# A change to a kernel

A Trainium2 kernel in Tile. Each change is traced through the code before it is run; then its result is given, and at the end why.

## The inputs

From the reference program:

~~~python
D_MODEL = 2048
BATCH = 1
SEQ = 256
DEPTH = 2
N_MIXERS = 4
HEAD_DIM = 128
N_SB_HEADS = D_MODEL // HEAD_DIM
N_FOX_HEADS = D_MODEL // HEAD_DIM
SWA_HEAD_DIM = 64
N_SWA_HEADS = D_MODEL // SWA_HEAD_DIM
N_SWA_KV_HEADS = N_SWA_HEADS // 8
WINDOW = 128
MLA_HEADS = D_MODEL // 128
Q_LORA = D_MODEL // 4
KV_LORA = D_MODEL // 8
QK_NOPE = 128
QK_ROPE = 64
V_HEAD = 128
ROPE_THETA = 10000.0
MEM_LEN = 256
MEM_HEADS = 4
MEM_HEAD_DIM = 128
D_FF = ((8 * D_MODEL // 3 + 255) // 256) * 256
CONV_WIDTH = 3
NUM_BUCKETS = 32
MAX_DISTANCE = 128
Q_BLOCK = 128
EPS = 1e-6
SB_W = N_SB_HEADS * HEAD_DIM
FOX_W = N_FOX_HEADS * HEAD_DIM
SWA_W = N_SWA_HEADS * SWA_HEAD_DIM
SWA_KV_W = N_SWA_KV_HEADS * SWA_HEAD_DIM
MLA_W = MLA_HEADS * V_HEAD
MEM_W = MEM_HEADS * MEM_HEAD_DIM
kernel_name = 'hybrid_interleaved_sb_fox_swa_mla'
~~~

The reference program's inputs, by name, type and shape:

~~~text
x: float32 [1, 256, 2048]
mem: float32 [1, 256, 2048]
positions: int32 [1, 256]
rel_bias: float32 [32, 32]
attn_norm: float32 [2, 2048]
mem_norm: float32 [2, 2048]
w_mem_kv: float32 [2, 2048, 1024]
ffn_norm: float32 [2, 2048]
ffn_w_up: float32 [2, 2048, 11264]
ffn_conv_w: float32 [2, 3, 11264]
ffn_conv_b: float32 [2, 11264]
ffn_w_down: float32 [2, 5632, 2048]
final_norm: float32 [2048]
sb_w_in: float32 [1, 2048, 6656]
sb_w_out: float32 [1, 2560, 2048]
fox_w_in: float32 [1, 2048, 6672]
fox_b_f: float32 [1, 16]
fox_w_out: float32 [1, 2560, 2048]
swa_w_in: float32 [0, 2048, 3072]
swa_sinks: float32 [0, 32]
swa_w_out: float32 [0, 2560, 2048]
mla_w_in: float32 [0, 2048, 1344]
mla_q_norm: float32 [0, 512]
mla_w_uq: float32 [0, 512, 3072]
mla_kv_norm: float32 [0, 256]
mla_w_ukv: float32 [0, 256, 4096]
mla_w_out: float32 [0, 2560, 2048]
~~~

## The kernel

This version passes the check below. Parts that the changes do not touch are left out, as marked.

~~~python
from contextlib import ExitStack
import concourse.bass as bass
import concourse.tile as tile
from concourse import mybir
from concourse._compat import with_exitstack
F32 = mybir.dt.float32
F32R = mybir.dt.float32r
BF16 = mybir.dt.bfloat16
AF = mybir.ActivationFunctionType
ALU = mybir.AluOpType
AX = mybir.AxisListType
P = 128
T = 256
HD = 128
MH = 4
EPS = 1e-6
SCALE = HD ** -0.5
NEG = -1e30
CW = 1024
SPARE = 7
AHEAD = 2
SHIFT = 16
RAW = 7
def thirds(nf):
    a = (nf + 2) // 3
    b = (nf - a + 1) // 2
    return [a, b, nf - a - b]
class Nothing:
    def __getattr__(self, name):
        return self
    def __call__(self, *args, **kwargs):
        return self
    def __getitem__(self, key):
        return self
class Ordered:
    def __init__(self, tc, engine):
        self.tc, self.engine, self.last = tc, engine, None
    def __getattr__(self, name):
        op = getattr(self.engine, name)
        def issue(*args, **kwargs):
            r = op(*args, **kwargs)
            if self.last is not None:
                self.tc.add_manual_dep(r.ins, self.last,
                                       mybir.DependencyInfo(mybir.DependencyClass.NoSync,
                                                            mybir.DependencyReason.DATA), reason="order")
            self.last = r.ins.name
            return r
        return issue
class Late:
    def __init__(self, trunk, items, lo, hi):
        self.trunk, self.items, self.lo, self.hi = trunk, items, lo, hi
    def __len__(self):
        return self.hi - self.lo
    def __iter__(self):
        for i in range(self.lo, self.hi):
            self.trunk.need(self.items, i + 1)
            yield self.items[i]
class Trunk:
    def __init__(self, ctx, tc, a, out, chunks):
        self.a, self.out = a, out
        self.KT = a["xT"].shape[1]
        self.NH = a["wq0"].shape[0]
        self.NF = a["wg0"].shape[0]
        self.chunks, self.moving, self.dry = (*chunks, False) if chunks is not None else ([], set(), True)
        if self.dry:
            no = Nothing()
            self.sp = self.act = self.dve = self.pool = self.pe = no
            self.cp = self.rawp = self.wp = self.padp = self.bigp = self.slots = no
            self.pairp = self.vp = self.sm = self.rp = self.acc = self.zp = self.misc = no
        else:
            nc = tc.nc
            self.sp, self.act, self.dve, self.pool, self.pe = (
                Ordered(tc, e) for e in (nc.sync, nc.scalar, nc.vector, nc.gpsimd, nc.tensor))
            pool = lambda n, b, **k: ctx.enter_context(tc.tile_pool(name=n, bufs=b, **k))
            psum = dict(space=bass.MemoryType.PSUM)
            self.padp = pool("pad", 1)
            self.bigp = pool("big", 1)
            self.wp = pool("w", 1)
            self.slots = pool("slots", MH + max(self.NH, self.KT) + SPARE)
            self.vp = pool("v", 1)
            self.pairp = pool("pair", 3)
            self.rawp = pool("raw", RAW)
            self.cp = pool("const", 1)
            self.sm = pool("small", 2)
            self.rp = pool("rp", 2)
            self.acc = pool("acc", 4, **psum)
# ... lines 87 to 90 left out
        self.chunk = self.loaded = self.copied = 0
        self.raws, self.ws, self.subs = {}, {}, []
    def nm(self, s):
        self.n += 1
        return f"{s}_{self.n}"
    def slot(self, dt=F32R, n=2 * T):
        return self.slots.tile([P, 2 * T], dt, tag="slot", name=self.nm("s"))[:, :n]
    def pair(self, dt=F32):
        return self.pairp.tile([P, 2, 384], dt, tag="pair", name=self.nm("p"))
    def small(self, tag, shape):
        return self.sm.tile(shape, F32, tag=tag, name=self.nm(tag))
    def acc_bank(self):
        return self.acc.tile([P, 2 * T], F32, tag="acc", name=self.nm("acc"))
    def misc_bank(self):
        return self.misc.tile([P, 2 * T], F32, tag="misc", name=self.nm("misc"))
    def pair_bank(self):
        return self.zp.tile([P, 2, 2 * T], F32, tag="zp", name=self.nm("zp"))
    def load(self, name, shape):
        t = self.cp.tile(shape, F32, tag=name, name=name)
        self.act.dma_start(t, self.a[name])
        return t
    def filled(self, name, value, n=P):
        t = self.cp.tile([P, n], F32, tag=name, name=name)
        self.pool.memset(t, value)
        return t
    def triangle(self, name, dt, op, inside, outside, cm, step, blocks=(0,)):
        n = (blocks[-1] + 1) * P
        t = self.slot(F32, n)
        self.pool.memset(t, inside)
        for b in blocks:
            d = t[:, b * P:(b + 1) * P]
            self.pool.affine_select(out=d, in_=d, compare_op=op, fill=outside, base=0, pattern=[[step, P]],
                                    channel_multiplier=cm)
        r = self.cp.tile([P, n], dt, tag=name, name=name)
        self.dve.tensor_copy(r, t)
        return r
    def consts(self):
        self.gains = self.load("gains", [P, 7, self.KT])
        self.mhalf = self.filled("mhalf", -0.5, 2)
        warm = self.small("ms", [P, 2])
        self.act.copy(warm, self.mhalf)
        self.ones = self.filled("ones", 1.0)
        self.ident = self.filled("ident", 0.0)
        self.pool.affine_select(out=self.ident, in_=self.ident, compare_op=ALU.not_equal, fill=1.0, base=0,
                                pattern=[[-1, P]], channel_multiplier=1)
    def late_consts(self):
        cp = self.cp
        self.cw = self.load("convw", [P, 2, 3, 2 * self.NF])
        self.cb = self.load("convb", [P, 2, 2 * self.NF])
        self.bf = self.load("bf", [P, P])
        self.identb = cp.tile([P, P], BF16, tag="identb", name="identb")
        self.dve.tensor_copy(self.identb, self.ident)
        self.negones = cp.tile([P, P], F32R, tag="negones", name="negones")
        self.dve.tensor_scalar(out=self.negones, in0=self.ones, scalar1=-1.0, scalar2=None, op0=ALU.mult)
        yield
        self.negL = self.triangle("negL", F32R, ALU.is_ge, -1.0, 0.0, 1, -1)
        yield
        self.mcausal = self.triangle("mcausal", BF16, ALU.is_ge, 0.0, NEG, 1, -1, (0, 1))
        yield
        self.U = self.triangle("U", F32, ALU.is_ge, 1.0, 0.0, -1, 1)
        self.fsum = cp.tile([P, P], F32, tag="fsum", name="fsum")
        self.pool.memset(self.fsum, 0.0)
        for r in range(0, 6 * self.NH, self.NH):
            for i in range(2):
                d = self.fsum[:, r:r + self.NH]
                self.pool.affine_select(out=d, in_=d, compare_op=ALU.not_equal, fill=1.0, base=-i * self.NH,
                                        pattern=[[-1, self.NH]], channel_multiplier=1)
        yield 3
        heads, self.gate_rows = [], []
        for i, name in enumerate(("queries", "keys")):
            t = cp.tile([P, self.NH], F32, tag=name, name=name)
            self.pool.memset(t, 0.0)
            for b in (0, 32, 64):
                self.pool.affine_select(out=t, in_=t, compare_op=ALU.not_equal, fill=1.0, base=-b - i * self.NH,
                                        pattern=[[-1, self.NH]], channel_multiplier=1)
            heads.append(t)
        yield 2
        for t, name in zip(heads, ("in_queries", "in_keys")):
            r = cp.tile([P, 1], F32, tag=name, name=name)
            self.dve.tensor_reduce(out=r, in_=t, axis=AX.X, op=ALU.add)
            self.gate_rows.append(r)
        self.head_rows = cp.tile([P, self.NH], F32, tag="head_rows", name="head_rows")
        self.dve.tensor_tensor(out=self.head_rows, in0=heads[0], in1=heads[1], op=ALU.add)
    def spawn(self, gen, delay=-1):
        self.bg.append([0, gen])
        if delay < 0:
            self.step(self.bg[-1])
        else:
            self.bg[-1][0] = delay
    def step(self, job):
        try:
            job[0] += next(job[1]) or 0
        except StopIteration:
            self.bg.remove(job)
    def tick(self):
        for job in list(self.bg):
            if job[0] > 0:
                job[0] -= 1
            else:
                self.step(job)
        for sub in self.subs:
            sub()
        self.subs = []
    def need(self, res, n):
        while len(res) < n:
            self.tick()
    def drain(self):
        while self.bg:
            self.tick()
    def load_chunk(self, i, pieces=1):
        src = self.chunks[i]
        n = src.shape[-1]
        raw = self.rawp.tile([P, CW], F32, tag="raw", name=self.nm("raw"))[:, :n]
        for j in range(pieces):
            s = slice(j * n // pieces, (j + 1) * n // pieces)
            self.sp.dma_start(raw[:, s], src[:, s])
        self.raws[i] = raw
    def weight(self, name, i):
        return self.wp.tile([P, CW + (SHIFT if name == "wl" else 0)], F32R, tag=f"{name}{i % (AHEAD + 1)}",
                            name=self.nm(name))
    def shift(self, i):
        return 0 if i in self.moving else SHIFT
    def split_pieces(self, i, pieces):
        raw = self.raws.pop(i)
        n = raw.shape[-1]
        wh, wl = self.weight("wh", i)[:, :n], self.weight("wl", i)[:, self.shift(i):self.shift(i) + n]
        self.ws[i] = (wh, wl)
        for j in range(pieces):
            s = slice(j * n // pieces, (j + 1) * n // pieces)
            self.act.copy(wh[:, s], raw[:, s])
            yield lambda s=s: self.dve.tensor_tensor(out=wl[:, s], in0=raw[:, s], in1=wh[:, s].bitcast(F32),
                                                     op=ALU.subtract)
    def split_chunk(self, i):
        self.subs.extend(self.split_pieces(i, 1))
    def stream(self, src, moving=False):
        if self.dry:
            if moving:
                self.moving.add(len(self.chunks))
            self.chunks.append(src)
            return Nothing(), Nothing()
        i = self.chunk
        self.chunk += 1
        last = len(self.chunks)
        last_load = min(i + AHEAD + RAW, self.loaded + 2, last)
        while self.loaded < last_load:
            self.load_chunk(self.loaded)
            self.loaded += 1
        while self.copied < min(i + AHEAD + 1, last):
            self.split_chunk(self.copied)
            self.copied += 1
        return self.ws.pop(i)
    def mm(self, out, l, r, start=False, stop=False):
        self.pe.matmul(out, l, r, start=start, stop=stop, skip_group_check=True)
    def mm3(self, out, lh, ll, rh, rl, start, stop):
        self.mm(out, lh, rh, start, False)
        self.mm(out, lh, rl, False, False)
        self.mm(out, ll, rh, False, stop)
    def colmm(self, ps, w, c0, acts, start, stop):
        wh, wl = w
        for i, x in enumerate(acts):
            s = slice((c0 + i) * P, (c0 + i + 1) * P)
            last = stop and i == len(acts) - 1
            self.mm(ps, wh[:, s], x, start and i == 0, last)
            self.mm(ps[:, :T], wl[:, s], x[:, :T], False, last)
            if i % 4 == 3 or i == len(acts) - 1:
                self.tick()
    def col_job(self, src, acts):
        per = CW // P
        for c in range(0, len(acts), per):
            part = acts[c:c + per]
            w = self.stream(src[:, c * P:(c + len(part)) * P])
            if c == 0:
                ps = self.acc_bank()
            self.colmm(ps, w, 0, part, c == 0, c + per >= len(acts))
        return ps
    def row_job(self, src, acts, before=None):
        nch = src.shape[0]
        for c in range(nch):
            wh, wl = self.stream(src[c], True)
            if before:
                before(c + 2)
            if c == 0:
                pss = [self.acc_bank() for _ in range(2)]
            for i in range(2):
                x = acts[2 * c + i]
                s = slice(i * 512, (i + 1) * 512)
                first, last = c == i == 0, c == nch - 1 and i == 1
                if before:
                    for j, (at, w) in enumerate(((0, wh), (T, wh), (0, wl))):
                        for b in range(2):
                            self.mm(pss[b], x[:, at + b * P:at + (b + 1) * P], w[:, s], first and j == 0,
                                    last and j == 2)
                else:
                    for b in range(2):
                        self.mm3(pss[b], x[:, b * P:(b + 1) * P], x[:, T + b * P:T + (b + 1) * P],
                                 wh[:, s], wl[:, s], first, last)
                self.tick()
        return pss
    def high(self, dst, src):
        self.act.copy(dst, src)
    def low(self, dst, src, high):
        self.dve.tensor_tensor(out=dst, in0=src, in1=high.bitcast(F32), op=ALU.subtract)
    def gain_high(self, dst, x, g):
        self.act.activation(dst[:, :T], x, AF.Copy, scale=g)
    def gain_low(self, dst, x, g):
        self.dve.scalar_tensor_tensor(out=dst[:, T:], in0=x, scalar=g, in1=dst[:, :T].bitcast(F32),
                                      op0=ALU.mult, op1=ALU.subtract)
    def new_ssq(self):
        return [self.rp.tile([P, T], F32, tag="ssq", name=self.nm("ssq"), bufs=1)]
    def square(self, ssq, x, k):
        sq = ssq[0] if k == 0 else self.slot(F32, T)
        self.act.activation(sq, x, AF.Square)
        return sq
    def add_square(self, ssq, sq, k):
        if k > 0:
            self.pool.tensor_tensor(out=ssq[0], in0=ssq[0], in1=sq, op=ALU.add)
        if k == self.KT - 1:
            ssq.append(None)
    def row_squares(self, name, ssq, lead):
        n = self.KT * P // 512
        part = self.small("part", [P, 2, n])
        pieces = [(b, q) for b in range(2) for q in range(n)]
        raws = []
        for j in range(len(pieces) + lead):
            if j < len(pieces):
                b, q = pieces[j]
                raws.append(self.slot(F32))
                self.sp.dma_start(raws[-1], self.a[name][b][:, q * 512:(q + 1) * 512])
            if j >= lead:
                b, q = pieces[j - lead]
                raw = raws[j - lead]
                self.act.activation(raw, raw, AF.Square, accum_out=part[:, b, q:q + 1])
            if j < len(pieces) + lead - 1:
                yield
        total = self.small("total", [P, 2])
        self.dve.tensor_reduce(out=total, in_=part, axis=AX.X, op=ALU.add)
        ssq.append(total)
    def rnorm(self, ssq, res, scaled=False, rows=False):
        while len(ssq) < (1 if rows else 2):
            yield
        if rows:
            sums = ssq[0]
        else:
            if ssq[1] is None:
                yield 1
            ps = self.misc_bank()
            parts = [sq for sq in ssq if sq is not None]
            for i, sq in enumerate(parts):
                for b in range(2):
                    self.mm(ps[:, b:b + 1], sq[:, b * P:(b + 1) * P], self.ones[:, 0:1], i == b == 0,
                            i == len(parts) - 1)
            yield
            sums = ps[:, 0:2]
        ms = self.small("ms", [P, 2])
        self.dve.tensor_scalar(out=ms, in0=sums, scalar1=1.0 / (self.KT * P), scalar2=EPS,
                               op0=ALU.mult, op1=ALU.add)
        rcol = self.small("rcol", [P, 2])
        self.pool.tensor_tensor(out=rcol, in0=ms, in1=self.mhalf, op=ALU.pow)
        yield
        if res is not None:
            res.append(rcol)
            yield
        self.rB_ps = ps = self.misc_bank()
        for b in range(2):
            self.mm(ps[:, b * P:(b + 1) * P], rcol[:, b:b + 1].to_broadcast([P, P]), self.ident, b == 0, True)
        yield
        rB = self.rp.tile([P, T], F32, tag="rB", name=self.nm("rB"))
        self.act.copy(rB, ps[:, :T])
        got = [rB]
        if scaled:
            rBs = self.rp.tile([P, T], F32, tag="rBs", name=self.nm("rBs"), bufs=1)
            self.dve.tensor_scalar(out=rBs, in0=rB, scalar1=SCALE, scalar2=None, op0=ALU.mult)
            got.append(rBs)
        res.extend(got)
    def halves(self, ps, rB):
        t = self.slot(F32, T)
        self.act.copy(t, ps[:, T:])
        self.dve.tensor_tensor(out=t, in0=ps[:, :T], in1=t, op=ALU.add)
        self.dve.tensor_tensor(out=t, in0=t, in1=rB, op=ALU.mult)
        return t
    def scaled_split(self, dst, ps, res, i):
        while len(res) <= i:
            yield
        t = self.halves(ps, res[i])
        yield
        self.high(dst[:, :T], t)
        yield
        self.low(dst[:, T:], t, dst[:, :T])
    def row_split(self, dst, pss, res):
        while not res:
            yield
        rcol = res[0]
        for b in range(2):
            s = rcol[:, b:b + 1]
            self.act.activation(dst[:, b, 0], pss[b], AF.Copy, scale=s)
            yield
            self.dve.scalar_tensor_tensor(out=dst[:, b, 1], in0=pss[b], scalar=s, in1=dst[:, b, 0].bitcast(F32),
                                          op0=ALU.mult, op1=ALU.subtract)
    def tri_values(self, v, hs, a_h, a_l, os_):
        ps = self.misc_bank()
        for i in range(2):
            q = ps[:, i * T:(i + 1) * T]
            h, l = a_h[:, i], a_l[:, i]
            self.mm3(q, v[:, 0, 0, hs[i]], v[:, 0, 1, hs[i]], h[:, :T], l[:, :T], i == 0, True)
            self.mm3(q[:, P:], v[:, 1, 0, hs[i]], v[:, 1, 1, hs[i]], h[:, T:], l[:, T:], False, True)
        yield from self.outputs(ps, os_)
    def outputs(self, ps, os_):
        yield
        for i, o in enumerate(os_):
            self.high(o[:, :T], ps[:, i * T:(i + 1) * T])
        yield
        for i, o in enumerate(os_):
            self.low(o[:, T:], ps[:, i * T:(i + 1) * T], o[:, :T])
    def strict(self, t):
        for b in (0, 2):
            d = t[:, :, b * P:(b + 1) * P]
            self.pool.affine_select(out=d, in_=d, compare_op=ALU.is_gt, fill=0.0, base=0,
                                    pattern=[[0, 2], [1, P]], channel_multiplier=-1)
    def sb_pair(self, qs, ks, v, hs, os_):
        z = self.pair_bank()
        for i in range(2):
            q, k = qs[i], ks[i]
            self.mm3(z[:, i, :T], k[:, :P], k[:, T:T + P], q[:, :T], q[:, T:], True, True)
            self.mm3(z[:, i, T:384], k[:, P:T], k[:, T + P:], q[:, P:T], q[:, T + P:], False, True)
        zz = z[:, :, :384]
        yield
        sp = self.pair()
        self.act.activation(sp, zz, AF.Abs)
        yield
        self.act.activation(sp, sp, AF.Exp, scale=-1.0)
        yield
        self.act.activation(sp, sp, AF.Ln, bias=1.0)
        yield
        self.dve.scalar_tensor_tensor(out=sp, in0=zz, scalar=0.0, in1=sp, op0=ALU.max, op1=ALU.add)
        yield
        self.strict(sp)
        yield
        sh, sl = self.pair(F32R), self.pair(F32R)
        self.high(sh, sp)
        yield
        self.low(sl, sp, sh)
        yield 1
        for i in range(2):
            for s in (sh[:, i], sl[:, i]):
                self.mm(z[:, i, :384], self.negL, s, stop=True)
                self.mm(z[:, i, P:T], self.negones, s[:, T:], stop=True)
        yield
        w = self.pair()
        self.act.activation(w, zz, AF.Exp)
        yield
        self.strict(w)
# ... lines 442 to 446 left out
        yield
        yield from self.tri_values(v, hs, ah, al, os_)
    def softmax(self, s, w, parts):
        n = len(parts)
        nmx, den, rec = (self.small(t, [P, 4]) for t in ("nmx", "den", "rec"))
        for i, (h, c) in enumerate(parts):
            self.dve.tensor_reduce(out=nmx[:, i:i + 1], in_=s[:, h, c], axis=AX.X, op=ALU.max, negate=True)
        yield
        for i, (h, c) in enumerate(parts):
            self.act.activation(w[h][:, c], s[:, h, c], AF.Exp, bias=nmx[:, i:i + 1], accum_out=den[:, i:i + 1])
        yield
        self.dve.reciprocal(rec[:, :n], den[:, :n])
        for i, (h, c) in enumerate(parts):
            self.dve.tensor_scalar(out=w[h][:, c], in0=w[h][:, c], scalar1=rec[:, i:i + 1], scalar2=None,
                                   op0=ALU.mult)
        yield 1
    def fox_gates(self, xg, res):
        KT, NH = self.KT, self.NH
        n = KT * NH
        raw = self.slot(F32, n).rearrange("p (k h) -> p k h", h=NH)
        self.sp.dma_start(raw, self.a["wf"])
        while len(res) < 3:
            yield
        rcol = res[0]
        W = 2 * NH
        wfs = []
        for k in range(0, KT, 4):
            wf = self.slot()
            parts = wf.rearrange("p (k r a h) -> p k r a h", k=4, a=2, h=NH)
            src = raw[:, k:k + 4].unsqueeze(2).to_broadcast([P, 4, P // W, NH])
# ... lines 477 to 481 left out
        ps = self.misc_bank()
# ... lines 483 to 489 left out
        ps = self.misc_bank()
# ... lines 491 to 508 left out
        ps = self.misc_bank()
# ... lines 510 to 513 left out
        c, rest = self.slot(F32, T), self.slot(F32, T)
        self.act.copy(c, ps[:, :T])
        yield
        hi, mid = self.slot(BF16, T), self.slot(BF16, T)
        c3 = self.slot(BF16, T)
        self.dve.tensor_copy(hi, c)
        self.dve.tensor_tensor(out=rest, in0=c, in1=hi, op=ALU.subtract)
# ... lines 521 to 526 left out
        queries, keys = self.gate_rows
        neg = self.small("neg", [P, 1])
        self.dve.tensor_scalar(out=neg, in0=queries, scalar1=-1.0, scalar2=None, op0=ALU.mult)
        ck, cq = (self.cp.tile([P, T], BF16, tag=n, name=n) for n in ("ck", "cq"))
        self.dve.tensor_scalar(out=ck, in0=c3, scalar1=keys[:, 0:1], scalar2=queries[:, 0:1],
                               op0=ALU.mult, op1=ALU.add)
        self.dve.tensor_scalar(out=cq, in0=c3, scalar1=neg[:, 0:1], scalar2=keys[:, 0:1],
                               op0=ALU.mult, op1=ALU.add)
        self.gates = [ck, cq]
    def fox_pair(self, qs, ks, v, hs, os_, h0):
        while not self.gates:
            yield
        ck, cq = self.gates
        ch = self.slot(BF16).rearrange("p (i q) -> p i q", i=2)
        for i in range(2):
            self.dve.tensor_scalar(out=ch[:, i], in0=cq, scalar1=self.head_rows[:, h0 + i:h0 + i + 1], scalar2=None,
                                   op0=ALU.mult)
        yield
        s = self.pair_bank()
        q0, q1, d = slice(0, P), slice(P, T), slice(T, 384)
        for i in range(2):
            q, k, z = qs[i], ks[i], s[:, i]
            self.mm3(z[:, :T], q[:, q1], q[:, T + P:], k[:, :T], k[:, T:], True, True)
            self.mm3(z[:, d], q[:, q0], q[:, T:T + P], k[:, q0], k[:, T:T + P], False, True)
            self.mm(z[:, :T], ch[:, i, q1], ck, stop=True)
            self.mm(z[:, d], ch[:, i, q0], ck[:, q0], stop=True)
            self.mm(z[:, P:384], self.identb, self.mcausal, stop=True)
        yield
        w = self.pair()
        yield from self.softmax(s, [w[:, i] for i in range(2)],
                                [(i, c) for i in range(2) for c in (slice(0, T), d)])
        pt = self.pair_bank()
# ... lines 559 to 566 left out
        yield
        yield from self.tri_values(v, hs, ph, pl, os_)
    def mem_pair(self, qs, h0, os_):
        s = self.pair_bank()
        for i in range(2):
            q, k = qs[i], self.memk[h0 + i]
            for b in range(2):
                self.mm3(s[:, i, b * T:(b + 1) * T], q[:, b * P:(b + 1) * P], q[:, T + b * P:T + (b + 1) * P],
                         k[:, :T], k[:, T:], b == 0, True)
        yield
        w = [self.slot(F32) for _ in range(2)]
        yield from self.softmax(s, w, [(i, slice(b * T, (b + 1) * T)) for i in range(2) for b in range(2)])
        pt = self.pair_bank()
        for i in range(2):
# ... lines 581 to 584 left out
        yield
        ph, pl = [self.slot() for _ in range(2)], [self.slot() for _ in range(2)]
        for i in range(2):
            self.high(ph[i], pt[:, i])
# ... lines 589 to 591 left out
        yield
        ps = self.misc_bank()
        for i in range(2):
            hs = slice((h0 + i) * HD, (h0 + i + 1) * HD)
            for m in range(2):
                mt = slice(m * T, (m + 1) * T)
                self.mm3(ps[:, i * T:(i + 1) * T], self.memv[:, m, 0, hs], self.memv[:, m, 1, hs],
                         ph[i][:, mt], pl[i][:, mt], i == m == 0, m == 1)
        yield from self.outputs(ps, os_)
    def then(self, gen, done, items):
        yield from gen
        done.extend(items)
    def mem_load(self, l, xm):
        KT = self.KT
        raws = {}
        for k in range(0, KT + 4, 2):
            if k < KT:
                raws[k] = self.slot(F32)
                self.sp.dma_start(raws[k], self.a["memT"][:, k:k + 2, :].rearrange("p a t -> p (a t)"))
            if k < 4:
                yield 3
                continue
            for j in range(2):
                m = k - 4 + j
                src = raws[k - 4][:, j * T:(j + 1) * T]
                g = self.gains[:, 2 + l, m:m + 1]
                t = self.slot()
                self.gain_high(t, src, g)
                yield
                self.gain_low(t, src, g)
                xm.append(t)
            if l == 0:
                yield
    def mem_norm(self, ssq):
        res = []
        yield from self.rnorm(ssq, res, rows=True)
        self.mrcol = self.cp.tile([P, 2], F32, tag="mrcol", name="mrcol")
        self.mrB = self.cp.tile([P, T], F32, tag="mrB", name="mrB")
        yield
        self.dve.tensor_copy(self.mrcol, res[0])
        self.dve.tensor_copy(self.mrB, res[1])
        self.mres.extend([self.mrcol, self.mrB])
    def mem_kv(self, l, xm):
        a = self.a
        self.need(xm, self.KT)
        self.memk = []
        for h in range(MH):
            ps = self.col_job(a[f"wmk{l}"][h], xm)
            t = self.bigp.tile([P, 2 * T], F32R, tag=f"memk{h}", name=self.nm("memk"))
            self.spawn(self.scaled_split(t, ps, self.mres, 1))
            self.memk.append(t)
        pss = self.row_job(a[f"wmv{l}"], xm)
        self.memv = self.bigp.tile([P, 2, 2, 512], F32R, tag="memv", name=self.nm("memv"))
        self.spawn(self.row_split(self.memv, pss, self.mres))
    def mixer(self, l, ssq, before=None):
        a, xg = self.a, self.xg
        os_, om, xm, res = [], [], [], []
        self.spawn(self.rnorm(ssq, res, True, rows=bool(before)), 15 if before else 2)
        if before:
            self.spawn(self.row_squares("xR", ssq, 6), 1)
            mssq = []
            self.spawn(self.row_squares("memR", mssq, 6), 10)
            self.spawn(self.mem_norm(mssq), 26)
        self.spawn(self.mem_load(l, xm), 12 if before else 3)
        if l == 1:
            self.spawn(self.fox_gates(xg, res), 0)
        for g in range(self.NH // 4):
            pss = self.row_job(a[f"wv{l}"][g], xg, before if g == 0 else None)
            if before and g == 0:
                self.spawn(self.late_consts())
            v = self.vp.tile([P, 2, 2, 512], F32R, tag="v", name=self.nm("v"))
            self.spawn(self.row_split(v, pss, res))
            for p in range(2):
                qs, ks, hs, oo = [], [], [], []
                for i in range(2):
                    h = 4 * g + 2 * p + i
                    for name, dst, r in (("wq", qs, 2), ("wk", ks, 1)):
                        ps = self.col_job(a[f"{name}{l}"][h], xg)
                        dst.append(self.slot())
                        self.spawn(self.scaled_split(dst[-1], ps, res, r))
                    hs.append(slice((2 * p + i) * HD, (2 * p + i + 1) * HD))
                    oo.append(self.slot())
                os_.extend(oo)
                if l == 0:
                    self.spawn(self.sb_pair(qs, ks, v, hs, oo), 2)
                else:
                    self.spawn(self.fox_pair(qs, ks, v, hs, oo, 4 * g + 2 * p), 1)
            if g == 0:
                self.mem_kv(l, xm)
        for p in range(MH // 2):
            qs, oo = [], []
            for i in range(2):
                ps = self.col_job(a[f"wqm{l}"][2 * p + i], xg)
                qs.append(self.slot())
                self.spawn(self.scaled_split(qs[-1], ps, res, 2))
                oo.append(self.slot())
            self.spawn(self.then(self.mem_pair(qs, 2 * p, oo), om, oo), 4 if p else 5)
        return os_, om
    def project(self, parts, done):
        for n0 in range(0, self.KT, 4):
            pss = []
            for i, (src, per, acts) in enumerate(parts):
                last = i == len(parts) - 1
                for j in range(0, 4, per):
                    w = self.stream(src(n0 + j))
                    for m in range(per):
                        if i == 0:
                            pss.append(self.acc_bank())
                        self.colmm(pss[j + m], w, m * len(acts), acts, i == 0, last)
                        if last:
                            self.spawn(self.add_to_x(n0 + j + m, pss[j + m], done))
    def add_to_x(self, n, ps, done):
        x = self.x[:, n]
        for half in (ps[:, T:], ps[:, :T]):
            self.dve.tensor_tensor(out=x, in0=half, in1=x, op=ALU.add)
        if done:
            yield
            yield from done(n)
    def next_norm(self, g):
        ssq = self.new_ssq()
        def done(n):
            x, gain = self.x[:, n], self.gains[:, g, n:n + 1]
            self.gain_high(self.xg[n], x, gain)
            sq = self.square(ssq, x, n)
            yield
            self.gain_low(self.xg[n], x, gain)
            self.add_square(ssq, sq, n)
        return ssq, done
    def to_rows(self):
        n = self.KT * P // 512
        self.xr = [pool.tile([P, n, 512], F32, tag=tag, name=f"xr{tag}")
                   for pool, tag in ((self.bigp, "memv"), (self.vp, "v"))]
        self.gain_rows = []
        for g in range(n):
            t = self.bigp.tile([P, 512], F32, tag=f"memk{g}", name=f"gr{g}")
            self.sp.dma_start(t, self.a["gainR"][:, g * 512:(g + 1) * 512])
            self.gain_rows.append(t)
        for k in range(0, self.KT, 2):
            ps = self.misc_bank()
            for b in range(2):
                for j in range(2):
# ... lines 733 to 735 left out
            for b in range(2):
                self.act.copy(self.xr[b][:, k // 4, k % 4 * P:(k % 4 + 2) * P], ps[:, b * T:(b + 1) * T])
            yield 1
    def project_rows(self, src, n, hid, lo, last):
# ... lines 740 to 742 left out
        for g in range(ng):
            pss = None
            held = AHEAD + 1 if last and g == ng - 1 else 1
            for c0 in [*range(nch - held), nch - held]:
                ws = []
                for c in range(c0, nch if c0 == nch - held else c0 + 1):
                    w = self.stream(src[g][:, c * CW:min((c + 1) * CW, n * 512)], True)
                    ws.extend((w, c, i) for i in range(min(2, n - 2 * c)))
                if pss is None:
                    pss = [self.acc_bank() for _ in range(2)]
                steps = [((b,), t) for b in range(2) for t in ws] if len(ws) > 2 else [((0, 1), t) for t in ws]
                for bs, ((wh, wl), c, i) in steps:
                    self.need(hid, lo + 2 * c + i + 1)
                    x, s = hid[lo + 2 * c + i], slice(i * 512, (i + 1) * 512)
                    end = 2 * c + i == n - 1
                    for b in bs:
                        self.mm3(pss[b], x[:, b * P:(b + 1) * P], x[:, T + b * P:T + (b + 1) * P],
                                 wh[:, s], wl[:, s], c == i == 0, end)
                    if len(bs) > 1 or i:
                        self.tick()
                    if end:
                        for b in bs:
                            self.spawn(self.add_to_rows(b, g, pss[b], last))
    def add_to_rows(self, b, g, ps, last):
        x = self.xr[b][:, g]
        self.dve.tensor_tensor(out=x, in0=ps, in1=x, op=ALU.add)
        if not last:
            return
        if g < 3:
            yield
        self.act.activation(self.slot(F32), x, AF.Square, accum_out=self.parts[b][:, g:g + 1])
# ... lines 774 to 779 left out
    def final_start(self):
        n = self.KT * P // 512
        self.y = self.x.rearrange("p (b k) t -> p b (k t)", b=2)
        self.parts = [self.small(f"part{b}", [P, n]) for b in range(2)]
    def finish(self, b):
        total, ms, r = (self.small(f"{t}{b}", [P, 1]) for t in ("total", "ms", "r"))
        self.dve.tensor_reduce(out=total, in_=self.parts[b], axis=AX.X, op=ALU.add)
        self.dve.tensor_scalar(out=ms, in0=total, scalar1=1.0 / (self.KT * P), scalar2=EPS, op0=ALU.mult, op1=ALU.add)
        self.pool.tensor_tensor(out=r, in0=ms, in1=self.mhalf[:, 0:1], op=ALU.pow)
        for g, dma in ((2, self.act), (0, self.sp), (1, self.act), (3, self.sp)):
            y = self.y[:, b, g * 512:(g + 1) * 512]
            if g == 2:
                self.act.activation(y, y, AF.Copy, scale=r)
            else:
                self.dve.tensor_scalar(out=y, in0=y, scalar1=r, scalar2=None, op0=ALU.mult)
            dma.dma_start(self.out[b][:, g * 512:(g + 1) * 512], y)
# ... lines 796 to 809 left out
    def gate(self, ps, rn, l, j, out):
        s = yield from self.conv(ps, rn, l, j)
        self.act.activation(s, s, AF.Silu)
        out.append(s)
    def value(self, ps, rn, l, j, gate, hid):
        c = yield from self.conv(ps, rn, l, self.NF + j)
        while not gate:
            yield
        self.dve.tensor_tensor(out=c, in0=c, in1=gate[0], op=ALU.mult)
        yield
        h = self.slot()
        self.high(h[:, :T], c)
        yield
        self.low(h[:, T:], c, h[:, :T])
        hid.append(h)
    def ffn(self, l, ssq):
        a = self.a
        rn, hid = [], []
# ... lines 828 to 850 left out
    def start(self):
        KT = self.KT
        def fetch(p):
            if 2 * p < KT:
                self.sp.dma_start(self.x[:, 2 * p:2 * p + 2], self.a["xT"][:, 2 * p:2 * p + 2])
        def prepare(p, piece=None):
            for k in (2 * p, 2 * p + 1) if 2 * p < KT else ():
                x, g = self.x[:, k], self.gains[:, 0, k:k + 1]
                self.gain_high(self.xg[k], x, g)
                low = next(piece) if piece else None
                self.gain_low(self.xg[k], x, g)
                if piece:
                    low()
# ... lines 864 to 873 left out
    def place(self):
        self.blank(self.padp, "pad", 1920)
        for i in range(AHEAD + 1):
            for name in ("wh", "wl"):
                t = self.weight(name, i)
                if not self.dry:
                    self.pool.memset(t[:, :1].bitcast(F32), 0.0)
            self.blank(self.wp, f"gap{i}", 512 - 4 * SHIFT)
    def blank(self, pool, tag, size):
        if not self.dry:
            t = pool.tile([P, size // 4], F32, tag=tag, name=tag)
            self.pool.memset(t[:, :1], 0.0)
    def run(self):
        KT = self.KT
        self.place()
        xg = self.bigp.tile([P, KT, 2 * T], F32R, tag="xg", name="xg")
        self.x = self.bigp.tile([P, KT, T], F32, tag="x", name="x")
# ... lines 891 to 893 left out
        ssq, before = self.start()
# ... lines 895 to 907 left out
def trunk_kernel(ctx, tc, arrays, out):
    order = Trunk(ctx, tc, arrays, out, None)
    order.run()
    Trunk(ctx, tc, arrays, out, (order.chunks, order.moving)).run()
def pack(i):
    import numpy as np
    f = {k: np.asarray(v) for k, v in i.items()}
    D = f["x"].shape[-1]
    KT = D // P
    NH = D // HD
    FF = f["ffn_w_down"].shape[1]
    NF = FF // P
    MW = MH * HD
    def cols(w):
        K, N = w.shape
        return np.ascontiguousarray(w.reshape(K // P, P, N // P, P).transpose(2, 1, 0, 3)).reshape(N // P, P, K)
    def rows(w):
        K, N = w.shape
        t = w.reshape(K // (2 * P), 2, P, N // 512, 512).transpose(3, 0, 2, 1, 4)
        return np.ascontiguousarray(t).reshape(N // 512, K // (2 * P), P, 1024)
    def act(x):
        return np.ascontiguousarray(x[0].T.reshape(KT, P, T).transpose(1, 0, 2))
    def vec(g):
        return g.reshape(g.shape[:-1] + (-1, P))
# ... lines 932 to 939 left out
    bf = np.zeros((P, P), np.float32)
# ... lines 941 to 967 left out
def kernel(**inputs):
# ... lines 969 to 973 left out
    aps = {k: nc.dram_tensor(f"in_{k}", v.shape, mybir.dt.from_np(v.dtype), kind="ExternalInput").ap()
           for k, v in arrays.items()}
    shape = (2, P, arrays["gainR"].shape[1])
    out = nc.dram_tensor("out_y", shape, F32, kind="ExternalOutput").ap()
# ... lines 978 to 983 left out
~~~

## The check

Each version is built for the chip and then run in the instruction-level simulator with its race detector on. The run must end, and the outputs must be finite and agree with the reference within bounds. A version can fail by a data race, a semaphore race, a deadlock, NaN or inf, wrong values, a read of memory that it has not written, or a refusal by the build. The simulator fills memory that was never written with NaN and refuses most reads of bytes that still belong to an earlier tile. Tile gives a tile its slot at its first write; tiles of one tag take their slots in the order in which the code first writes them, while other ready work may be reordered; a deadlock over slots is found when the kernel is built. The race detector takes semaphore waits and drains, with what follows from them, as order. Queue order serves between TensorE's matmuls and transposes, except in the row-tile case below; on another engine it does not order a compute instruction's write after an earlier compute instruction's read, whatever the distance. It also counts as data races, when nothing orders them, two engines on one PSUM bank and 32-partition quadrant, reads included; two matmuls from different row tiles of one tiling mode into one bank and quadrant; and two Pool instructions in which different Q7 cores both read or both write the same 16 partitions, the cores being counted from each operand's start partition. A wait on an engine's compute instruction covers its earlier compute instructions. Most reads of SBUF or PSUM bytes last written under another tensor's name are refused, padding included.

## Change 1, to the kernel above

~~~diff
--- before.py
+++ after.py
@@ -121,9 +121,10 @@
             d = t[:, b * P:(b + 1) * P]
             self.pool.affine_select(out=d, in_=d, compare_op=op, fill=outside, base=0, pattern=[[step, P]],
                                     channel_multiplier=cm)
+        yield 1
         r = self.cp.tile([P, n], dt, tag=name, name=name)
         self.dve.tensor_copy(r, t)
-        return r
+        setattr(self, name, r)
     def consts(self):
         self.gains = self.load("gains", [P, 7, self.KT])
         self.mhalf = self.filled("mhalf", -0.5, 2)
@@ -135,19 +136,17 @@
                                 pattern=[[-1, P]], channel_multiplier=1)
     def late_consts(self):
         cp = self.cp
-        self.cw = self.load("convw", [P, 2, 3, 2 * self.NF])
-        self.cb = self.load("convb", [P, 2, 2 * self.NF])
-        self.bf = self.load("bf", [P, P])
         self.identb = cp.tile([P, P], BF16, tag="identb", name="identb")
         self.dve.tensor_copy(self.identb, self.ident)
         self.negones = cp.tile([P, P], F32R, tag="negones", name="negones")
         self.dve.tensor_scalar(out=self.negones, in0=self.ones, scalar1=-1.0, scalar2=None, op0=ALU.mult)
         yield
-        self.negL = self.triangle("negL", F32R, ALU.is_ge, -1.0, 0.0, 1, -1)
-        yield
-        self.mcausal = self.triangle("mcausal", BF16, ALU.is_ge, 0.0, NEG, 1, -1, (0, 1))
-        yield
-        self.U = self.triangle("U", F32, ALU.is_ge, 1.0, 0.0, -1, 1)
+        yield from self.triangle("negL", F32R, ALU.is_ge, -1.0, 0.0, 1, -1)
+        yield
+        yield from self.triangle("mcausal", BF16, ALU.is_ge, 0.0, NEG, 1, -1, (0, 1))
+        yield
+        yield from self.triangle("U", F32, ALU.is_ge, 1.0, 0.0, -1, 1)
+        yield
         self.fsum = cp.tile([P, P], F32, tag="fsum", name="fsum")
         self.pool.memset(self.fsum, 0.0)
         for r in range(0, 6 * self.NH, self.NH):
@@ -171,6 +170,10 @@
             self.gate_rows.append(r)
         self.head_rows = cp.tile([P, self.NH], F32, tag="head_rows", name="head_rows")
         self.dve.tensor_tensor(out=self.head_rows, in0=heads[0], in1=heads[1], op=ALU.add)
+        yield 20
+        self.bf = self.load("bf", [P, P])
+        self.cw = self.load("convw", [P, 2, 3, 2 * self.NF])
+        self.cb = self.load("convb", [P, 2, 2 * self.NF])
     def spawn(self, gen, delay=-1):
         self.bg.append([0, gen])
         if delay < 0:
@@ -306,62 +309,55 @@
             self.pool.tensor_tensor(out=ssq[0], in0=ssq[0], in1=sq, op=ALU.add)
         if k == self.KT - 1:
             ssq.append(None)
-    def row_squares(self, name, ssq, lead):
+    def row_norm(self, name, out, lead):
         n = self.KT * P // 512
         part = self.small("part", [P, 2, n])
-        pieces = [(b, q) for b in range(2) for q in range(n)]
-        raws = []
-        for j in range(len(pieces) + lead):
-            if j < len(pieces):
-                b, q = pieces[j]
-                raws.append(self.slot(F32))
-                self.sp.dma_start(raws[-1], self.a[name][b][:, q * 512:(q + 1) * 512])
+        raws = [self.bigp.tile([P, n, 512], F32, tag="memv", name=self.nm("row"))[:, q] for q in range(n)]
+        raws += [self.bigp.tile([P, 512], F32, tag=f"memk{q}", name=self.nm("row")) for q in range(n)]
+        for j in range(2 * n + lead):
+            if j < 2 * n:
+                self.sp.dma_start(raws[j], self.a[name][j // n][:, j % n * 512:(j % n + 1) * 512])
             if j >= lead:
-                b, q = pieces[j - lead]
-                raw = raws[j - lead]
-                self.act.activation(raw, raw, AF.Square, accum_out=part[:, b, q:q + 1])
-            if j < len(pieces) + lead - 1:
+                i = j - lead
+                self.act.activation(raws[i], raws[i], AF.Square, accum_out=part[:, i // n, i % n:i % n + 1])
+            yield
+        total, ms, rcol = (self.small(t, [P, 2]) for t in ("total", "ms", "rcol"))
+        self.dve.tensor_reduce(out=total, in_=part, axis=AX.X, op=ALU.add)
+        self.dve.tensor_scalar(out=ms, in0=total, scalar1=1.0 / (self.KT * P), scalar2=EPS, op0=ALU.mult, op1=ALU.add)
+        self.pool.tensor_tensor(out=rcol, in0=ms, in1=self.mhalf, op=ALU.pow)
+        yield 1
+        out.append(rcol)
+    def rnorm(self, ssq, res, scaled=False, rcol=None):
+        if rcol is None:
+            while len(ssq) < 2:
                 yield
-        total = self.small("total", [P, 2])
-        self.dve.tensor_reduce(out=total, in_=part, axis=AX.X, op=ALU.add)
-        ssq.append(total)
-    def rnorm(self, ssq, res, scaled=False, rows=False):
-        while len(ssq) < (1 if rows else 2):
-            yield
-        if rows:
-            sums = ssq[0]
-        else:
-            if ssq[1] is None:
-                yield 1
+            yield 1
             ps = self.misc_bank()
-            parts = [sq for sq in ssq if sq is not None]
-            for i, sq in enumerate(parts):
-                for b in range(2):
-                    self.mm(ps[:, b:b + 1], sq[:, b * P:(b + 1) * P], self.ones[:, 0:1], i == b == 0,
-                            i == len(parts) - 1)
-            yield
-            sums = ps[:, 0:2]
-        ms = self.small("ms", [P, 2])
-        self.dve.tensor_scalar(out=ms, in0=sums, scalar1=1.0 / (self.KT * P), scalar2=EPS,
-                               op0=ALU.mult, op1=ALU.add)
-        rcol = self.small("rcol", [P, 2])
-        self.pool.tensor_tensor(out=rcol, in0=ms, in1=self.mhalf, op=ALU.pow)
-        yield
-        if res is not None:
-            res.append(rcol)
-            yield
-        self.rB_ps = ps = self.misc_bank()
+            for b in range(2):
+                self.mm(ps[:, b:b + 1], ssq[0][:, b * P:(b + 1) * P], self.ones[:, 0:1], b == 0, True)
+            yield
+            ms = self.small("ms", [P, 2])
+            self.dve.tensor_scalar(out=ms, in0=ps[:, 0:2], scalar1=1.0 / (self.KT * P), scalar2=EPS,
+                                   op0=ALU.mult, op1=ALU.add)
+            rcol = [self.small("rcol", [P, 2])]
+            self.pool.tensor_tensor(out=rcol[0], in0=ms, in1=self.mhalf, op=ALU.pow)
+            yield
+        while not rcol:
+            yield
+        rcol = rcol[0]
+        res.append(rcol)
+        yield
+        ps = self.misc_bank()
         for b in range(2):
             self.mm(ps[:, b * P:(b + 1) * P], rcol[:, b:b + 1].to_broadcast([P, P]), self.ident, b == 0, True)
         yield
         rB = self.rp.tile([P, T], F32, tag="rB", name=self.nm("rB"))
         self.act.copy(rB, ps[:, :T])
-        got = [rB]
+        res.append(rB)
         if scaled:
             rBs = self.rp.tile([P, T], F32, tag="rBs", name=self.nm("rBs"), bufs=1)
             self.dve.tensor_scalar(out=rBs, in0=rB, scalar1=SCALE, scalar2=None, op0=ALU.mult)
-            got.append(rBs)
-        res.extend(got)
+            res.append(rBs)
     def halves(self, ps, rB):
         t = self.slot(F32, T)
         self.act.copy(t, ps[:, T:])
@@ -622,9 +618,9 @@
                 xm.append(t)
             if l == 0:
                 yield
-    def mem_norm(self, ssq):
+    def mem_norm(self, rcol):
         res = []
-        yield from self.rnorm(ssq, res, rows=True)
+        yield from self.rnorm(None, res, False, rcol)
         self.mrcol = self.cp.tile([P, 2], F32, tag="mrcol", name="mrcol")
         self.mrB = self.cp.tile([P, T], F32, tag="mrB", name="mrB")
         yield
@@ -646,19 +642,20 @@
     def mixer(self, l, ssq, before=None):
         a, xg = self.a, self.xg
         os_, om, xm, res = [], [], [], []
-        self.spawn(self.rnorm(ssq, res, True, rows=bool(before)), 15 if before else 2)
         if before:
-            self.spawn(self.row_squares("xR", ssq, 6), 1)
-            mssq = []
-            self.spawn(self.row_squares("memR", mssq, 6), 10)
-            self.spawn(self.mem_norm(mssq), 26)
+            xcol, mcol = [], []
+            self.spawn(self.rnorm(None, res, True, xcol), 15)
+            self.spawn(self.row_norm("xR", xcol, 8), 0)
+            self.spawn(self.row_norm("memR", mcol, 13), 18)
+            self.spawn(self.mem_norm(mcol), 30)
+            self.spawn(self.late_consts(), 3)
+        else:
+            self.spawn(self.rnorm(ssq, res, True), 2)
         self.spawn(self.mem_load(l, xm), 12 if before else 3)
         if l == 1:
             self.spawn(self.fox_gates(xg, res), 0)
         for g in range(self.NH // 4):
             pss = self.row_job(a[f"wv{l}"][g], xg, before if g == 0 else None)
-            if before and g == 0:
-                self.spawn(self.late_consts())
             v = self.vp.tile([P, 2, 2, 512], F32R, tag="v", name=self.nm("v"))
             self.spawn(self.row_split(v, pss, res))
             for p in range(2):
~~~

### Trace

1. The diff, hunk by hunk.
- `triangle` becomes a generator: select, `yield 1`, copy, `setattr`. It touches one "slot" tile and the cp tags negL, mcausal and U.
- `late_consts` delegates to it. The `cw`, `cb` and `bf` loads move behind `yield 20`.
- `row_squares` becomes `row_norm`. The pieces move from "slot" to bigp tags "memv" and "memk{q}" (bufs=1), and `rcol` is computed there.
- `rnorm` loses `rows` and gains `rcol`. It appends to `res` one result at a time, and `self.rB_ps` goes.
- `mem_norm` takes `rcol`.
- `mixer` spawns: rnorm at 15, xR at 0 with lead 8, memR at 18 with lead 13, mem_norm at 30, late_consts at 3, mem_load unchanged at 12.

2. `triangle`: is any constant read before it exists? late_consts first steps on tick 4. negL is selected on tick 5 and copied on tick 7 (`yield 1` costs one idle tick). `self.negL` is read in `sb_pair`, which is spawned after four col jobs that follow the 16 ticks of the first `row_job`. mcausal and U follow a few ticks later and are used in layer 1 or in left-out lines. All names are set in time, so this closes.

3. `late_consts` tail: `cw` and `cb` serve the ffn, whose lines are partly left out, and `bf` serves the gates. `yield 20` ends tens of ticks into layer 0, and layer 0's mixer has hundreds of ticks (each col job of 16 acts gives 4, with 40 such jobs). They are loaded before the ffn.

4. `rnorm`: consumers wait with `while len(res) <= i`, so separate appends are safe. `row_split` needs only `res[0]`. With `rcol=xcol`, `while not rcol: yield` waits for row_norm. The Pool `pow` takes `ms` and `mhalf`, both [P, 2] in SBUF, which is legal. For later norms `ssq[1]` is None by way of `add_square`, so using `ssq[0]` alone loses nothing there. Whether a left-out line reads `self.rB_ps` cannot be seen, so nothing rests on it.

5. `row_norm` buffers. n = 2048 / 512 = 4. The line is
`raws = [self.bigp.tile([P, n, 512], F32, tag="memv", name=self.nm("row"))[:, q] for q in range(n)]`.
The `tile` call sits inside the comprehension, so it runs four times. The result is not four quarters of one 8 KiB tile but four tiles named row_…, each 8 KiB, all of tag "memv" in a pool with one slot. raws[0] is quarter 0 of the first, raws[1] quarter 1 of the second, and so on. The four memk tiles have distinct tags and are single. The space per tag is unchanged: 4·512·4 = 8192 bytes against 2·2·512·4 = 8192, and 2048 bytes for each memk.

6. What frees the slot? raws[1] gets it at its first write, the DMA of j = 1, and only once raws[0] is released. That needs every access of raws[0] done, the last being `self.act.activation(raws[i], raws[i], AF.Square, ...)` at j = lead. For xR, lead = 8, so the DMAs of j = 1, 2 and 3 all precede Square 0 in the code. This alone is not a cycle, since Square 0 needs only the DMA of j = 0. The question is what lies in front of Square 0 on its engine and behind DMA 1 on its queue, because `Ordered` chains each engine: `self.tc.add_manual_dep(r.ins, self.last, ...)`. Nothing on sp can be scheduled before DMA 1, and nothing on act may overtake.

7. The xR case by ticks. `row_job` gives 2 ticks per chunk. xR is spawned at delay 0, so DMA 0 is on tick 1, DMA 1 on tick 2 (end of chunk 0) and Square 0 on tick 9 (chunk 4). By then act has been given `self.act.copy(wh[:, s], raw[:, s])` for chunks up to i + 2 = 6. Loads follow `min(i + AHEAD + RAW, self.loaded + 2, last)`. If few chunks were loaded before stream 0 (three, say, gives five after it), chunk 5 is loaded at stream 1, behind DMA 1, and copied at stream 3, ahead of Square 0: a cycle. With seven or more preloaded, the cap of 9 covers chunks 0 to 8 and the copies escape. The preload count and the x fetches are in left-out lines of `start`, so this case stays open.

8. The memR case against the weight stream. Delay 18 puts DMA 0 on tick 19, DMA 1 on tick 20, and Square 0 (j = 13) on tick 32. The first row job uses ticks 1 to 16 (8 chunks), and col jobs also give 2 ticks per 8 acts. Tick 20 ends stream 9, and tick 32 ends stream 15. The copy at stream 15 is chunk 17. In steady state stream i has loaded through chunk i + 8, so chunk 17 was loaded at stream 9, before DMA 1. The weight copies just escape here.

9. The memR case against `mem_load`, whose lines are all printed. Delay 12 gives:
- tick 13: k = 0, sp loads raws[0]; `yield 3`
- tick 17: k = 2, sp loads raws[2]; `yield 3`
- tick 21: k = 4, sp loads raws[4]; then gain_high from raws[0]
- ticks 22 and 23: the rest of k = 4
- tick 24: k = 6, sp loads raws[6]; gain_high from raws[2]
- tick 27: k = 8, gain_high from raws[4]

`gain_high` is `self.act.activation(dst[:, :T], x, AF.Copy, scale=g)`, on act.

So on sp: memR DMA 1 (tick 20), then the memT load of raws[4] (tick 21). On act: gain_high of raws[4] (tick 27), then memR Square 0 (tick 32). Extra ticks from `need` would shift all jobs alike, since one `tick` serves the whole list.

10. The cycle: memR DMA 1 needs the memv slot → release of memR row 0 → Square 0 → (act order) gain_high of raws[4] → DMA of memT k = 4 → (sp order) memR DMA 1. No schedule breaks it: both chains are forced by `Ordered`, and tiles of one tag take their slot in code order. No left-out line alters these steps, and a wait of xR for the same slot only adds to it.

11. Remaining places. `memk{q}` of memR waits for the xR Squares on ticks 13 to 16, and memR DMAs 4 to 7 come on ticks 23 to 26, so those single tiles are already past their last reader in the code. `memk0` of `mem_kv` comes after both. Each Square reads bytes its own DMA wrote under the same tile name. The small tags "total", "ms" and "rcol" have two slots for the two row norms, whose ends are far apart. Nothing here fails earlier.

12. Weighing. Certain: the slot cycle of step 10, over tag "memv" with one slot, caused by four `tile()` calls where one tile would have been needed. Possible and earlier: the same kind of cycle in xR, depending on unseen preloads. Both are of one kind, and the build finds them while scheduling. No race or wrong value can be reached before it. The forecast is a deadlock over slots.

Verdict before the run: it deadlocks (chance of passing: 4 in 100).

### Result

The version deadlocked.

~~~text
DeadlockException: Deadlock detected!
Tile row_73_502 (needed by I-519, InstDMACopy from kernel.py::41) is waiting for a slot of tag 'memv' of pool 'big' (bufs=1); all of that tag's slots are held by row_72_501.
If the tiles on a line above must be live at the same time, raise bufs= for their tag or give some of them another tag.
  line 975, in kernel: with tile.TileContext(nc) as tc:
~~~

## Trying a fix

Steps 5 and 6 find the fault, and step 10 its memR cycle. `row_73_502`, needed by I-519, is a second `row` tile of tag `memv`; `row_72_501` holds the one slot. The repair must take the tile once and slice four quarters.

~~~diff
--- before.py
+++ after.py
@@ -313,5 +313,6 @@
         n = self.KT * P // 512
         part = self.small("part", [P, 2, n])
-        raws = [self.bigp.tile([P, n, 512], F32, tag="memv", name=self.nm("row"))[:, q] for q in range(n)]
+        row = self.bigp.tile([P, n, 512], F32, tag="memv", name=self.nm("row"))
+        raws = [row[:, q] for q in range(n)]
         raws += [self.bigp.tile([P, 512], F32, tag=f"memk{q}", name=self.nm("row")) for q in range(n)]
         for j in range(2 * n + lead):
~~~

Each `row_norm` now takes `memv` once, so DMAs 1 to 3 wait for no release. The memR tile is first written on tick 19, after the xR Squares of those quarters on ticks 9 to 12, and its own Squares end on tick 35, before `mem_kv`. Space stays 8192 bytes. The build reached scheduling, so no unseen reader of `rB_ps` stopped the code. The remaining risk is a hidden cycle over `slot` or a race in the moved loads. Chance of passing: 87 in 100.

The patched version passed the check.

The pass confirms that one `memv` tile per `row_norm`, cut into quarters, removes the circle; it does not show which pair of rows the message named, and the patched version was not run on a chip. The patch cures the fault for the check and adds no order within a row. It keeps both leads and the staging tags, while memR still waits for xR's quarters. Within one `row_norm` the `memk{q}` tiles have distinct tags, and those of memR are first written on ticks 23 to 26, after the xR Squares on ticks 13 to 16, so no other printed place needs mending. Taking one tile is not the only possible repair.

## Why change 1 failed

A tile that needs a one-slot tag waits until the last use of the tile that holds it, and `Ordered` forbids an engine to pull that use ahead of earlier work. The slot rule comes from the description of the check and from the message, the order from the code. Before the change the row pieces used the "slot" tag, with 4 + 16 + 7 = 27 slots, so several could be in flight.

On a chip. The build stops while the instructions are being ordered, so no program exists and nothing reaches a chip.

The trace in hindsight. Steps 5, 9 and 10 decided it. Recounted, ticks 20, 21, 27 and 32 hold, as do the stream figures of step 8. Step 7 rested on left-out preloads and stayed open. The patched version does not settle it, since it removes the extra tiles from the xR rows and the memR rows alike. That the message speaks of the memR rows is therefore likely at most. The open question about `self.rB_ps` in step 4 is closed by the pass.

To carry over. When a change moves staging buffers into a tag with few slots, count the `tile` calls, those in loops and comprehensions included. For each tile that must wait for a slot, check whether the last use of the tile that holds it depends, through the data or the fixed engine order, on anything queued behind the waiting first write.
